# A change to a kernel

A Trainium2 kernel in raw Bass. Each change is traced through the code before it is run; then its result is given, and at the end why.

## The inputs

From the reference program:

~~~python
D_MODEL = 1024
BATCH = 1
SEQ = 128
DEPTH = 1
DEC_BATCH = 1
DEC_SEQ = 1024
PAST_LEN = 128
GRID_W = 64
D_FOURIER = 512
N_FOURIER_GROUPS = 8
FOURIER_GROUP = D_FOURIER // N_FOURIER_GROUPS
D_RWKV = D_MODEL - D_FOURIER
HEAD_SIZE = 64
N_RWKV_HEADS = D_RWKV // HEAD_SIZE
DECAY_LORA = 64
ICLR_LORA = 64
GATE_LORA = 128
D_RWKV_IN = 3 * D_RWKV + 2 * DECAY_LORA + 2 * ICLR_LORA + GATE_LORA
D_IN = D_FOURIER + D_RWKV_IN
D_FF = 2816
N_MOD = 9
RMS_EPS = 1e-6
GN_EPS = 64e-5
kernel_name = 'hybrid_fnet_rwkv7_diffusion_step'
_drawn_inputs = setup_inputs
def setup_inputs(seed: int = 0) -> dict:
    key = jax.random.key(seed)
    ks = jax.random.split(key, 32)
    f32 = jnp.float32
    def nrm(k, shape, s):
        return jax.random.normal(k, shape, f32) * s
    def unif(k, shape, lo, hi):
        return jax.random.uniform(k, shape, f32, lo, hi)
    L = DEPTH
    st_shape = (DEC_BATCH, DEPTH, N_RWKV_HEADS, HEAD_SIZE, HEAD_SIZE)
    return {
        'x_prompt': nrm(ks[0], (BATCH, SEQ, D_MODEL), 1.0),
        'x_sample': nrm(ks[1], (DEC_BATCH, DEC_SEQ, D_MODEL), 1.0),
        'state_fwd': nrm(ks[2], st_shape, 0.5),
        'state_bwd': nrm(ks[3], st_shape, 0.5),
        'c': nrm(ks[4], (DEC_BATCH, D_MODEL), 1.0),
        'c_ctx': nrm(ks[5], (D_MODEL,), 1.0),
        'w_mod': nrm(ks[6], (L, D_MODEL, N_MOD * D_MODEL), 0.5 * D_MODEL ** -0.5),
        'b_mod': nrm(ks[7], (L, N_MOD * D_MODEL), 0.02),
        'norm_g': 1.0 + nrm(ks[8], (L, 3, D_MODEL), 0.05),
        'ffn_w_gate': nrm(ks[9], (L, 2, D_MODEL, D_FF), D_MODEL ** -0.5),
        'ffn_w_up': nrm(ks[10], (L, 2, D_MODEL, D_FF), D_MODEL ** -0.5),
        'ffn_w_down': nrm(ks[11], (L, 2, D_FF, D_MODEL), D_FF ** -0.5),
        'w_in': nrm(ks[12], (L, D_MODEL, D_IN), D_MODEL ** -0.5),
        'shift_mu': unif(ks[13], (L, D_RWKV_IN), 0.2, 0.8),
        'decay_w0': unif(ks[14], (L, 2, D_RWKV), -6.0, -1.0),
        'decay_w2': nrm(ks[15], (L, 2, DECAY_LORA, D_RWKV), 0.5 * DECAY_LORA ** -0.5),
        'iclr_a0': nrm(ks[16], (L, 2, D_RWKV), 0.1),
        'iclr_a2': nrm(ks[17], (L, 2, ICLR_LORA, D_RWKV), 0.5 * ICLR_LORA ** -0.5),
        'gate_g2': nrm(ks[18], (L, GATE_LORA, D_RWKV), GATE_LORA ** -0.5),
        'k_k': 0.85 + nrm(ks[19], (L, D_RWKV), 0.05),
        'k_a': 1.0 + nrm(ks[20], (L, D_RWKV), 0.05),
        'r_k': nrm(ks[21], (L, D_RWKV), 0.1),
        'ln_x_w': 1.0 + nrm(ks[22], (L, D_RWKV), 0.05),
        'ln_x_b': nrm(ks[23], (L, D_RWKV), 0.02),
        'w_out': nrm(ks[24], (L, D_MODEL, D_MODEL), D_MODEL ** -0.5),
        'final_norm': 1.0 + nrm(ks[25], (D_MODEL,), 0.05),
    }
def setup_inputs(seed=0):
    import zlib
    import numpy as np
    out = dict(_drawn_inputs(seed))
    spreads = {}
    factors = {'state_fwd': 8.0, 'state_bwd': 8.0, 'ln_x_w': 8.0, 'ln_x_b': 34.479}
    for name, (base, spread) in spreads.items():
        noise = np.random.default_rng([zlib.crc32(name.encode()), seed]).standard_normal(out[name].shape)
        drawn = base * np.exp(spread * noise) if base else spread * noise
        out[name] = jnp.asarray(drawn.astype(out[name].dtype))
    for name, factor in factors.items():
        out[name] = (out[name] * factor).astype(out[name].dtype)
    return out
~~~

## The kernel

This version passes the check below. Parts that the changes do not touch are left out, as marked.

~~~python
from contextlib import ExitStack
from itertools import count
import numpy as np
import concourse.bass as bass
from concourse import mybir
ALU = mybir.AluOpType
ACT = mybir.ActivationFunctionType
F32 = mybir.dt.float32
F32R = mybir.dt.float32r
BF16 = mybir.dt.bfloat16
P = 128
D = 1024
# ... lines 13 to 17 left out
NC = 3
CW = T // NC
# ... lines 20 to 26 left out
HS = 64
NCH = T // HS
SCH = TS // HS
BI = 16
NZ = 15
DECAY = float(np.exp(-0.5))
RMS_EPS = 1e-6
GN_EPS = 64e-5
PRM = {}
for _name, _n in (("c", 8), ("c_ctx", 8), ("norm_g", 24), ("final_norm", 8), ("shift_mu", 15), ("w0", 8), ("a0", 8),
                  ("k_k", 4), ("k_a", 4), ("r_k", 4), ("ln_w", 4), ("ln_b", 4)):
    PRM[_name] = sum(n for _, n in PRM.values()), _n
NPRM = sum(n for _, n in PRM.values())
C_ID, C_MASK, C_ONE, C_BLK, C_CLS, C_OFF = 0, 128, 384, 512, 640, 644
# ... lines 41 to 63 left out
class Steps:
    def __init__(self, sem, names):
        self.sem, self.names, self.n = sem, list(names), 0
        self.count = {name: i + 1 for i, name in enumerate(self.names)}
        assert len(self.count) == len(self.names)
    def did(self, name, ins):
        assert self.names[self.n] == name, (self.names[self.n], name)
        self.n += 1
        ins.then_inc(self.sem, 1)
    def wait(self, eng, name):
        eng.wait_ge(self.sem, self.count[name])
# ... lines 75 to 77 left out
    def sem(self, name):
        s = self.ctx.enter_context(self.nc.semaphore(name))
        self.sems.append(s)
        return s
# ... lines 82 to 98 left out
def keep_clock(pe, sb, out, columns, n=1):
    for _ in range(n):
        pe.matmul(out[:, 0:columns], sb["cst"][:, C_ID:C_ID + P], sb["cst"][:, 0:columns], start=True, stop=True)
# ... lines 102 to 114 left out
        pe_t = Steps(pe_s, ["prm", "bias"] + [f"x{n}" for n in range(2 * NT)])
        dve_t = Steps(dve_s, ["prm", "bias"] + [f"x{n}" for n in range(0, 2 * NT, 2)])
        act_t = Steps(act_s, [f"x{n}" for n in range(1, 2 * NT, 2)])
# ... lines 118 to 163 left out
                dve_t.did("prm", dve.tensor_copy(sb["prm"][:, :], ps[:, 6, 0:NPRM]))
                pe_t.wait(dve, "bias")
                dve_t.did("bias", dve.tensor_copy(sb["bmod"][:, :], ps[:, 7, 0:NMOD * KD]))
# ... lines 167 to 179 left out
        turned, quad_copied, own, done = st.sem("turned"), st.sem("quad_copied"), st.sem("own"), st.sem("done")
# ... lines 181 to 241 left out
                steps = Steps(done, ["bias", "sc", "g", "h0", "h2"])
                steps.did("bias", dve.tensor_tensor(mod[:, :, :], mod[:, :, :],
                                                    sb["bmod"][:, :].unsqueeze(2).to_broadcast([P, NMOD * KD, 2]), ALU.add))
# ... lines 245 to 251 left out
                    last = dve.tensor_tensor(m, m, sb["prm"][:, at + i * KD:at + (i + 1) * KD].unsqueeze(2)
                                             .to_broadcast([P, KD, 2]), ALU.mult)
# ... lines 254 to 258 left out
        self.sb, self.i, self.h_hi, self.h_lo, self.inv, self.ps, self.stats, self.banks = \
            sb, i, h_hi, h_lo, inv, ps, stats, banks
        self.sq, self.nrm, self.acc = tmp
        self.final = h_lo is None
        self.pe_t = Steps(st.sem("norm_pe"), [f"{n}{c}" for c in range(NC) for n in ("sum", "wide")])
        self.act_t = Steps(st.sem("norm_act"), [
            *self.names("sq", 0, 0, KD), *self.names("sq", 1, 0, KD // 2), "sqrt0", *self.names("sq", 1, KD // 2, KD),
            *self.hi(0, 0, 3), "sqrt1", *self.hi(0, 3, KD),
            *[x for k in range(4) for x in (*self.names("sq", 2, 2 * k, 2 * k + 2), *self.hi(1, k, k + 1))],
            *self.hi(1, 4, 6), "sqrt2", *self.hi(1, 6, KD), *self.hi(2, 0, KD)])
        self.dve_t = Steps(st.sem("norm_dve"), [
            *self.names("acc", 0, 1, KD), *self.names("acc", 1, 1, KD // 2), "ms0", *self.names("acc", 1, KD // 2, KD),
            "inv0", "wide0", *self.chunk(0, 0, 2), "ms1", *self.chunk(0, 2, 4), "inv1", *self.chunk(0, 4, 5), "wide1",
            *self.chunk(0, 5, KD + 1),
            *[x for k in range(4) for x in (*self.names("acc", 2, max(1, 2 * k), 2 * k + 2), *self.chunk(1, k, k + 1))],
            *self.chunk(1, 4, 6), "ms2", *self.chunk(1, 6, 7), "inv2", *self.chunk(1, 7, 8), "wide2",
            *self.chunk(1, 8, KD + 1), *self.chunk(2, 0, KD + 1)])
    @staticmethod
    def names(name, c, first, last):
        return [f"{name}{c}_{k}" for k in range(first, last)]
# ... lines 279 to 322 left out
        inv = self.inv[:, c * NC:(c + 1) * NC]
# ... lines 324 to 354 left out
        cols = slice(c * NC, (c + 1) * NC)
# ... lines 356 to 358 left out
        inv = self.inv[:, c * NC:(c + 1) * NC]
# ... lines 360 to 365 left out
    def dve_head(self, dve):
        self.dve_sums(dve, 0, 1, KD)
        self.dve_sums(dve, 1, 1, KD // 2)
        self.dve_mean(dve, 0)
        self.dve_sums(dve, 1, KD // 2, KD)
        self.dve_inverse(dve, 0)
        self.dve_widen(dve, 0)
# ... lines 373 to 380 left out
        rstd, x = self.ps[:, self.banks[c], 0:CW], self.sb["x"]
# ... lines 382 to 410 left out
    G0, U0, G1, U1, D0, D1 = range(UNITS)
# ... lines 412 to 490 left out
                def split(g, u):
                    act.wait_ge(raw_in[u % RAW], (g * 2 + (u // RAW + 1)) * 16)
                    act.activation(w_hi[:, u, :], raw[:, u % RAW, :], ACT.Copy).then_inc(w_hi_s, 1)
# ... lines 494 to 529 left out
                def split(g, u):
                    dve.wait_ge(w_hi_s, g * UNITS + (u + 1))
                    dve.tensor_tensor(w_lo[:, u, :], raw[:, u % RAW, :], w_hi[:, u, :].bitcast(F32), ALU.subtract)\
                       .then_inc(w_lo_s, 1)
# ... lines 534 to 682 left out
                mt = Steps(mu_s, ["m0", "m1", "m2", "m3", "one", "up", "down"])
# ... lines 684 to 744 left out
        pe_t = Steps(st.sem("pe_s"), ["p0", "p1", "h"] + TOK + ["prompt", "mid"] + [f"{n}{j}" for j in range(NP) for n in "SC"])
        dve_t = Steps(st.sem("dve_s"), ["zero", "first", "e", "o"] + [n for n in TOK if n[0] == "e"] + ["mid"] +
                      [f"{n}{j}" for j in range(NP) for n in ("plus", "minus")])
        act_t = Steps(st.sem("act_s"), ["p0", "p1", "h"] + [n for n in TOK if n[0] == "o"] + ["prompt"] +
                      [f"S{j}" for j in range(NP)])
# ... lines 750 to 855 left out
        act_t = Steps(st.sem("act_s"), ["w0", "w1"] + [f"m{k}" for k in range(KD)] + [f"w{o}" for o in range(2, KD)])
        dve_t = Steps(st.sem("dve_s"), ["w0", "w1"] + [f"m{k}" for k in range(KD)] +
                      [n for o in range(KD) for n in [f"x{o}_{c}" for c in range(NC)] + [f"w{o + 2}"] * (o + 2 < KD)])
        pe_t = Steps(st.sem("pe_s"), [f"o{o}_{c}" for o in range(KD) for c in range(NC)])
# ... lines 860 to 939 left out
        self.reset = sbuf("reset", [P, T], BF16)
        self.w2, self.a2, self.g2 = sbuf("w2", [P, P]), sbuf("a2", [P, P]), sbuf("g2", [P, P])
        self.pp = sbuf("pp", [P, 10])
        self.pn = sbuf("pn", [P, 10])
        self.kk = sbuf("kk", [P, T])
        self.sq = sbuf("sq", [P, T])
        self.bonus = sbuf("bonus", [P, T])
        self.inv = sbuf("inv", [P, 2 * NT])
        self.rkv = sbuf("rkv", [P, 3, T])
        self.ar = sbuf("ar", [P, 2, 2, T])
        self.bk = sbuf("bk", [P, 2, NCH, 2, HS])
        self.gr = sbuf("gr", [P, 2, 2, NCH, 2 * HS])
        self.bt = sbuf("bt", [P, 2, NCH, P])
        self.sv = sbuf("sv", [P, 2, 2, NCH, HS])
        wt = sbuf("wt", [P, 2, 2, NCH, HS])
        self.work = sbuf("work", [P, 6144])
        self.pc = sbuf("pc", [P, 2, NCH])
        self.m = sbuf("m", [P, 2, 2, HS])
        self.mp = sbuf("mp", [P, 2, HS])
        self.m0 = sbuf("m0", [P, 2, HS])
        self.st = sbuf("st", [P, 2, HS])
# ... lines 961 to 964 left out
        self.sw, self.ai = [[w[:, n * T:(n + 1) * T] for n in (m, m + 1)] for m in (0, 2)]
        self.e1, self.e2 = [[g[:, n * T:(n + 1) * T] for n in (m, m + 1)] for m in (4, 6)]
def by_chunk(t):
    return t.rearrange("p (c n) -> p c n", c=NCH)
def reverse(t, d):
    return t[:, ::-1] if d else t
def head_sums(pe, sb, ps, x, tiles=range(NT)):
    for t in tiles:
        last = pe.matmul(ps[:, 2 * t:2 * t + 2], x[:, t * P:(t + 1) * P], sb["cst"][:, C_BLK:C_BLK + P:HS],
                         start=True, stop=True)
    return last
def spread(pe, sb, ps, wide, c):
    for t in range(NC):
        last = pe.matmul(ps[:, t * P:(t + 1) * P], wide[:, (c * NC + t) * P:(c * NC + t + 1) * P],
                         sb["cst"][:, C_ID:C_ID + P], start=True, stop=True)
    return last
# ... lines 981 to 992 stand in the diff
        self.io, self.sb, self.rw, self.zd, self.p, self.ps = io, sb, rw, zd, p, ps
# ... lines 994 to 1007 stand in the diff
        return self.rw.pn[:, PP[name]:PP[name] + 1]
    def sync(self, sp):
        rw, cols = self.rw, bass.ds(self.p * P, P)
        for n in (1, 0, 2):
            sp.dma_start(rw.rkv[:, n, :], self.zd[bass.ds(self.p + NP * n, 1), :, :].rearrange("a p t -> p (a t)"))\
              .then_inc(self.z_in[n], 16)
        for dst, name, sem in ((rw.w2, "decay_w2", self.w_in[0]), (rw.a2, "iclr_a2", self.w_in[1])):
            sp.dma_start(dst[:, :], self.io[name][0].rearrange("d i n -> (d i) n")[:, cols]).then_inc(sem, 16)
    def pe(self, pe, i):
        rw = self.rw
# ... lines 1018 to 1039 left out
    def act(self, act, i):
        rw, t = self.rw, self.act_t
        if i == 0:
            act.wait_ge(self.z_in[1], 16)
            self.dve_t.wait(act, "ka1")
            t.did("kraw", act.activation(rw.kk[:, :], rw.rkv[:, 1, :], ACT.Identity, scale=self.par("k_k")))
            t.wait(act, "kraw")
            t.did("sq", act.activation(rw.sq[:, :], rw.kk[:, :], ACT.Square))
        for name in self.act_names(i):
            if name == "sqrt":
# ... lines 1050 to 1109 stand in the diff
        lora_in, lora_s, ones = st.sem("lora_in"), st.sem("lora_s"), st.sem("ones")
        zeros, zeros_out = st.sem("zeros"), st.sem("zeros_out")
        prep = Prep(st, io, sb, rw, zd, 0, ps)
        with st.block() as block:
# ... lines 1114 to 1139 left out
            def _(dve):
                dve.memset(rw.reset[:, :], 1.0).then_inc(ones, 1)
# ... lines 1142 to 1149 stand in the diff
    inv = rw.mp[:, 0, 0:2 * NT]
    par = lambda n: rw.pp[:, PP[n]:PP[n] + 1]
    with Stage(nc) as st, nc.psum_tensor(fresh("p_ps"), [P, 8, 512], F32) as ps:
        lo, hi = ps[:, 0:3, 0:CW], ps[:, 3:6, 0:CW]
        pe_t = Steps(st.sem("pe_s"), ["mean", "gate", "var", "rstd"])
        dve_t = Steps(st.sem("dve_s"), ["y", "centre", "var", "inv", "wide", "norm", "bonus", "gate"])
        act_t = Steps(st.sem("act_s"), ["sq", "sqrt", "affine"])
# ... lines 1157 to 1200 left out
                dve_t.did("bonus", dve.tensor_tensor(y, y, rw.bonus[:, :], ALU.add))
                pe_t.wait(dve, "gate")
                dve_t.wait(dve, "bonus")
                dve_t.did("gate", dve.tensor_tensor(b3(y), hi, b3(y), ALU.mult))
# ... lines 1205 to 1208 left out
def rw_pair(nc, io, sb, rw, zd, md, nd, ud, utd, p, done, more):
    GC, NU = 3, 6
    NG, NB, LANES = NCH // GC, NCH // NU, 2 * 2 * NCH
    G1 = 2 * NG
    rows_of = [slice(HS * h, HS * h + HS) for h in range(2)]
    work, ident = rw.work, sb["cst"][:, C_ID:C_ID + P]
    rkv = rw.rkv[:, :, :].rearrange("p n t -> p (n t)")
# ... lines 1216 to 1223 left out
    at = rw.bk[:, :, :, 0, :]
    y, yb, rows = rw.y[:, :], work[:, 2 * T:3 * T], rw.kk[:, :]
    cols = lambda t, c: t[:, c * CW:(c + 1) * CW]
    norm_inv = rw.mp[:, 0, 0:2 * NT]
    par = lambda n: rw.pp[:, PP[n]:PP[n] + 1]
    order = [list(range(SCH, NCH)) + list(range(SCH)), list(range(NCH - 1, SCH - 1, -1)) + list(range(SCH - 1, -1, -1))]
    NPC = NCH - SCH
    SD = [(i, d) for i in range(NCH) for d in range(2)]
# ... lines 1232 to 1238 stand in the diff
    jobs += many("u", 0, 0, 2 * NB) + many("f", 1, 0, NB) + many("z", 1, 0, NB) + many("y", 0, 0, NB) + post("gate", NC)
    jobs += many("b", 1, 0, NG) + many("w", 1, 0, NB) + many("a", 1, 0, NB) + many("q", 1, 0, NB) + many("rkk", 0, 0, NC)
    jobs += many("x", 1, 0, NB) + many("u", 1, 0, 2 * NB) + many("y", 1, 0, NB)
    name = lambda k, d, n: f"{k}{d}_{n}"
    on_act = lambda k, d, n: k in ("n", "v", "s", "b", "a", "z", "f", "q", "y") or k == "u" and n % 2 == 0
# ... lines 1244 to 1261 stand in the diff
    act_names += act_of("u", 0) + act_of("f", 1) + act_of("z", 1) + names("affine", 0, 0, NC * done) + act_of("y", 0)
    act_names += act_of("b", 1) + act_of("a", 1) + act_of("q", 1) + act_of("u", 1) + act_of("y", 1)
    with Stage(nc) as st, nc.psum_tensor(fresh("g_ps"), [P, 8, 512], F32) as ps:
        pe_t = Steps(st.sem("pe_s"), [name(*job) for job in jobs])
        dve_t = Steps(st.sem("dve_s"), dve_names)
        act_t = Steps(st.sem("act_s"), act_names)
        pool_t = Steps(st.sem("pool_s"), ["zero", "one"])
        n_out, n_in, u_out, u_in, t_out, t_in = ([st.sem(f"{n}{d}") for d in range(2)]
# ... lines 1270 to 1280 stand in the diff
            if on_act(k, d, n):
# ... lines 1282 to 1284 left out
        with st.block() as block:
            @block.sync
            def _(sp):
# ... lines 1288 to 1318 left out
                if done:
                    pe_t.wait(sp, name("gate", 0, NC - 1))
                sp.dma_start(rw.g2[:, :], io["gate_g2"][0][:, bass.ds(p * P, P)]).then_inc(g_in, 16)
                if done:
                    dve_t.wait(sp, name("gate", 0, NC - 1))
                    sp.dma_start(md[bass.ds(p + (NP - 1), 1), :, :].rearrange("a p t -> p (a t)"), y).then_inc(y_out, 16)
                if more:
                    pe_t.wait(sp, name("x", 1, NB - 1))
                    dve_t.wait(sp, name("rkk", 0, NC - 1))
# ... lines 1328 to 1336 stand in the diff
                    sp.wait_ge(u_in[d], 16)
# ... lines 1338 to 1343 left out
            def _(pool):
                both = work[0:LANES, 2 * T + 1024:2 * T + 2048]
# ... lines 1346 to 1361 left out
            def _(pe):
# ... lines 1363 to 1368 left out
                def pair(k, d, q, count, one):
                    for j in range(count):
                        for h in range(2):
                            ins = one(ps[:, bank[k, d, 2 * q + h], :], rows_of[h], h, q * count + j, j)
                            if j == count - 1:
                                pe_t.did(name(k, d, 2 * q + h), ins)
                for n, (k, d, q) in enumerate(jobs):
# ... lines 1376 to 1437 left out
                    elif k == "y":
                        copied(pe, "x", d, q)
# ... lines 1440 to 1449 stand in the diff
                    elif k == "rstd":
                        dve_t.wait(pe, "wide")
# ... lines 1452 to 1455 left out
                for job in jobs[-8:]:
                    copied(pe, *job)
# ... lines 1458 to 1465 stand in the diff
                    spe_t.did(f"S{i}_{d}", last)
                def m_part(i, d):
# ... lines 1468 to 1500 stand in the diff
                six = out.rearrange("p (c n) -> p c n", c=NU)
                cs = slice(q * NU, (q + 1) * NU)
# ... lines 1503 to 1532 left out
            def _(dve):
                did = dve_t.did
                def ends(d):
                    act_t.wait(dve, f"P{d}")
                    did(f"pc{d}", dve.tensor_copy(rw.pc[:, d, :], rw.e1[d][:, 0 if d else HS - 1::HS]))
                def read(d):
                    start = slice(HS - 1, HS) if d else slice(0, 1)
                    here, before = (slice(0, HS - 1), slice(1, HS)) if d else (slice(1, HS), slice(0, HS - 1))
                    a, k = by_chunk(rw.ar[:, d, 0, :]), by_chunk(rw.kk[:, :])
                    did(f"first{d}", dve.tensor_copy(a[:, :, start], k[:, :, start]))
                    did(f"A{d}", dve.tensor_tensor(a[:, :, here], k[:, :, here], by_chunk(rw.e1[d])[:, :, before], ALU.mult))
                def write(d, n):
                    if n == 0:
                        act_t.wait(dve, f"iP{d}")
                    did(f"{'BK'[n]}{d}", dve.tensor_tensor(rw.bk[:, d, :, n, :], rw.bk[:, d, :, n, :], by_chunk(rw.e2[d]), ALU.mult))
                def receive(d):
                    did(f"R{d}", dve.tensor_tensor(rw.ar[:, d, 1, :], rw.rkv[:, 0, :], rw.e1[d], ALU.mult))
                def outside(d):
                    mask = sb["cst"][:, C_OFF + d * HS:C_OFF + (d + 1) * HS].unsqueeze(1).to_broadcast([P, NU, HS])
                    for q in range(NB):
                        act_t.wait(dve, name("n", d, q))
                        did(name("n", d, q), dve.tensor_tensor(
                            noff[d][:, q * NU:(q + 1) * NU, :],
                            ps[:, bank["n", d, q], 0:NU * HS].rearrange("p (c n) -> p c n", c=NU), mask, ALU.mult))
                def masked(d, q):
                    g, h = divmod(q, 2)
                    pe_t.wait(dve, name("g", d, q))
                    mask = sb["cst"][:, C_MASK + d * P:C_MASK + (d + 1) * P].unsqueeze(1).to_broadcast([P, GC, P])
                    did(name("g", d, q), dve.tensor_tensor(
                        rw.gr[:, d, h, g * GC:(g + 1) * GC, :],
                        ps[:, bank["g", d, q], 0:GC * P].rearrange("p (c n) -> p c n", c=GC), mask, ALU.mult))
                def invert(d, a, b):
                    for r in range(a, b):
# ... lines 1566 to 1573 left out
                        rows, cs = (slice(j + 1, BI), slice(0, j + 1)) if d else (slice(0, j), slice(j, BI))
# ... lines 1575 to 1583 left out
                def product(k, d):
                    for q in range(NB):
                        pe_t.wait(dve, name(k, d, q))
                        xs = x[d][:, q * NU:(q + 1) * NU, :]
                        did(name(k, d, q), dve.tensor_tensor(
                            xs, xs, ps[:, bank[k, d, q], 0:NU * HS].rearrange("p (c n) -> p c n", c=NU),
                            ALU.subtract if k == "w" else ALU.add))
# ... lines 1591 to 1617 stand in the diff
                receive(1)
                if done:
                    for c in range(NC):
                        did(name("mean", 0, c), dve.scalar_tensor_tensor(cols(y, c), out_of("mean", c), -1.0 / HS, cols(y, c),
                                                                         ALU.mult, ALU.add))
# ... lines 1623 to 1636 left out
                if done:
                    act_t.wait(dve, "sqrt")
                    did("inv", dve.reciprocal(norm_inv, norm_inv))
                    dve_t.wait(dve, "inv")
# ... lines 1641 to 1646 stand in the diff
                        act_t.wait(dve, name("affine", 0, c))
                        did(name("bonus", 0, c), dve.tensor_tensor(cols(y, c), cols(y, c), cols(rw.bonus, c), ALU.add))
                    for c in range(NC):
# ... lines 1650 to 1655 stand in the diff
                inner(1)
                if done:
                    act_t.wait(dve, name("affine", 0, NC - 1))
                did("pp", dve.tensor_copy(rw.pp[:, :], rw.pn[:, :]))
# ... lines 1660 to 1680 stand in the diff
                    for job in jobs:
                        if job[:2] == (k, d) and on_act(*job):
# ... lines 1683 to 1690 stand in the diff
                drain("s", 0)
# ... lines 1692 to 1695 left out
                if done:
                    for c in range(NC):
                        dve_t.wait(act, name("mean", 0, c))
# ... lines 1699 to 1706 left out
                if done:
                    for c in range(NC):
                        dve_t.wait(act, name("rstd", 0, c))
                        act_t.did(name("affine", 0, c), act.activation(cols(y, c), cols(y, c), ACT.Identity, bias=par("ln_b"),
                                                                       scale=par("ln_w")))
# ... lines 1712 to 1715 left out
                drain("u", 1)
# ... lines 1717 to 1736 stand in the diff
        nd, ud, utd = ([nc.dram_tensor(f"{n}_dram{d}", [P * T + HS], F32).ap() for d in range(2)] for n in ("n", "u", "ut"))
# ... lines 1738 to 1743 left out
def mixer(nc, io, sb, zd, md, xd):
    with nc.sbuf_tensor("mx_u", [P, NP, T], F32) as u:
        with nc.sbuf_tensor("h1_hi", [P, KD, T], F32R) as h_hi, nc.sbuf_tensor("h1_lo", [P, KD, T], F32R) as h_lo:
            project_stage(nc, io, sb, h_hi, h_lo, zd, u)
        fourier_stage(nc, io, sb, u, md, xd)
def out_stage(nc, io, sb, y):
    with Stage(nc) as st, nc.psum_tensor("ou_ps", [P, 8, 512], F32) as ps, nc.sbuf_tensor("ou_y", [P, 4, D], F32) as rows, \
            nc.sbuf_tensor("ou_n", [P, 3, T], F32) as tmp, nc.sbuf_tensor("ou_inv", [P, NT], F32) as inv:
# ... lines 1752 to 1795 left out
def program(nc, io, upto=99):
    with ExitStack() as ctx:
# ... lines 1798 to 1801 left out
        zd = nc.dram_tensor("z_dram", [NZ, P, T], F32).ap()
        md = nc.dram_tensor("mixed_dram", [KD, P, T], F32).ap()
        xd = nc.dram_tensor("x_dram", [KD, P, T], F32).ap()
        with nc.sbuf_tensor("x", [P, KD, T], F32) as x:
# ... lines 1806 to 1808 left out
            with nc.sbuf_tensor("h0_hi", [P, KD, T], F32R) as h_hi, nc.sbuf_tensor("h0_lo", [P, KD, T], F32R) as h_lo:
# ... lines 1810 to 1812 left out
        with nc.sbuf_tensor("x_again", [P, KD, T], F32) as x:
            sb["x"] = x
            output_stage(nc, io, sb, md, xd)
            if upto >= 3:
                with nc.sbuf_tensor("h2_hi", [P, KD, T], F32R) as h_hi, nc.sbuf_tensor("h2_lo", [P, KD, T], F32R) as h_lo:
# ... lines 1818 to 1836 left out
~~~

## The check

Each version is built for the chip and then run in the instruction-level simulator with its race detector on. The run must end, and the outputs must be finite and agree with the reference within bounds. A version can fail by a data race, a semaphore race, a deadlock, NaN or inf, wrong values, a read of memory that it has not written, or a refusal by the build. The simulator fills memory that was never written with NaN and refuses most reads of bytes that still belong to an earlier tile.

## Change 1, to the kernel above

~~~diff
--- before.py
+++ after.py
@@ -981,12 +981,14 @@
 def widen(eng, wide, inv):
     return eng.tensor_copy(wide.rearrange("p (u n) -> p u n", n=HS), inv[:, :].unsqueeze(2).to_broadcast([P, 2 * NT, HS]))
 PP = {n: i for i, n in enumerate(("w0_0", "w0_1", "a0_0", "a0_1", "k_k", "k_a", "r_k", "ln_w", "ln_b", "one_ka"))}
-PREP_PE = {1: ("ss_0", "a0_0"), 2: ("ss_1", "a0_1"), 3: ("ss_2", "a0_2"), 4: ("a1_0", ), 5: ("a1_1", ), 6: ("a1_2", ),
-           7: ("kk_0", ), 8: ("kk_1", ), 9: ("kk_2", ), 10: ("w0_0", ), 11: ("w0_1", ), 12: ("w0_2", ),
-           13: ("w1_0", ), 14: ("w1_1", ), 15: ("w1_2", )}
-PREP_ACT = {4: ("sqrt", ), 5: ("kda0", ), 7: ("kda1", )}
-PREP_DVE = {1: ("ss_0", ), 2: ("ss_1", ), 3: ("ss_2", ), 5: ("inv", "wide"), 6: ("kd0", ), 8: ("kk_0", "kd1"), 9: ("kk_1", ),
-            10: ("kk_2", ), 11: ("ak0", ), 12: ("ak1", ), 13: ("kds", ), 14: ("rkk", ), 15: ("scan0", ), 16: ("scan1", )}
+PREP_PE = {0: ("a0_0", ), 1: ("a0_1", ), 2: ("ss_0", "ss_1"), 3: ("ss_2", ), 4: ("a0_2", ), 5: ("w0_0", ), 6: ("w0_1", ),
+           7: ("kk_0", ), 8: ("kk_1", ), 9: ("kk_2", ), 10: ("w0_2", ), 11: ("a1_0", ), 12: ("a1_1", ), 13: ("a1_2", ),
+           14: ("w1_0", ), 15: ("w1_1", ), 16: ("w1_2", )}
+PREP_ACT = {2: ("kda0_0", ), 3: ("kda0_1", ), 4: ("sqrt", ), 6: ("kda0_2", ), 13: ("kda1_0", ), 14: ("kda1_1", ), 15: ("kda1_2", )}
+PREP_DVE = {3: (("ss_0", "ss_1"), ("kd0_0", )), 4: (("ss_2", ), ("kd0_1", )), 5: ((), ("inv", )), 6: (("wide", ), ()),
+            7: (("kd0_2", ), ("scan0_0", )), 8: (("kk_0", ), ("scan0_1", )), 9: (("kk_1", ), ()), 10: (("kk_2", ), ("ak0_0", )),
+            11: (("ak0_1", ), ("scan0_2", )), 12: (("ak0_2", ), ()), 13: (("ak1_0", ), ()), 14: (("kd1_0", ), ("ak1_1", )),
+            15: (("kd1_1", ), ("ak1_2", )), 16: (("kd1_2", ), ("scan1_0", )), 17: (("scan1_1", ), ("scan1_2", ))}
 class Prep:
     ITEMS = [name for i in sorted(PREP_PE) for name in PREP_PE[i]]
     def __init__(self, st, io, sb, rw, zd, p, ps):
@@ -994,14 +996,14 @@
         self.z_in, self.w_in = [st.sem(f"z_in{n}") for n in range(3)], [st.sem(f"w_in{n}") for n in range(2)]
         self.pe_t = Steps(st.sem("prep_pe"), self.ITEMS)
         self.act_t = Steps(st.sem("prep_act"), ["kraw", "sq"] + [x for i in range(NCH) for x in self.act_names(i)])
-        self.dve_t = Steps(st.sem("prep_dve"), ["pn", "ka1"] + [x for i in range(NCH) for x in self.dve_names(i)])
+        self.dve_t = Steps(st.sem("prep_dve"), ["pn", "ka1"] + [x for i in range(NCH) for slot in range(2) for x in self.dve_names(i, slot)])
     def items(self, i):
         return list(PREP_PE.get(i, ()))
     def act_names(self, i):
         out = [x for x in self.items(i) if x[0] in "wa"]
         return out + list(PREP_ACT.get(i, ()))
-    def dve_names(self, i):
-        return list(PREP_DVE.get(i, ()))
+    def dve_names(self, i, slot):
+        return list(PREP_DVE.get(i, ((), ()))[slot])
     def of(self, name):
         return (self.act_t if name[0] in "wa" else self.dve_t)
     def par(self, name):
@@ -1050,60 +1052,54 @@
                 self.dve_t.wait(act, "ss_2")
                 t.did(name, act.activation(rw.inv[:, :], rw.inv[:, :], ACT.Sqrt))
             elif name.startswith("kda"):
-                d = int(name[-1])
-                t.wait(act, f"a{d}_{NC - 1}")
-                t.did(name, act.activation(rw.bk[:, d, :, 1, :], by_chunk(rw.ai[d]), ACT.Identity, bias=self.par("one_ka"),
-                                           scale=self.par("k_a")))
+                d, c = int(name[3]), int(name[-1])
+                cs = slice(c * NCH // NC, (c + 1) * NCH // NC)
+                t.wait(act, f"a{d}_{c}")
+                t.did(name, act.activation(rw.bk[:, d, cs, 1, :], by_chunk(rw.ai[d])[:, cs], ACT.Identity,
+                                           bias=self.par("one_ka"), scale=self.par("k_a")))
             else:
                 d, c = int(name[1]), int(name[-1])
                 self.pe_t.wait(act, name)
                 dst = (rw.sw if name[0] == "w" else rw.ai)[d]
                 t.did(name, act.activation(dst[:, c * CW:(c + 1) * CW], self.ps[:, self.ITEMS.index(name) % 2, 0:CW],
                                            ACT.Sigmoid, bias=self.par(f"{name[0]}0_{d}")))
-    def dve(self, dve, i):
+    def dve_head(self, dve):
+        at, t = PRM["w0"][0], self.dve_t
+        t.did("pn", dve.tensor_copy(
+            self.rw.pn[:, 0:9].unsqueeze(2),
+            self.sb["prm"][:, at:at + 36].rearrange("p (n f) -> p n f", f=4)[:, :, bass.ds(self.p, 1)]))
+        t.wait(dve, "pn")
+        t.did("ka1", dve.tensor_scalar(self.par("one_ka"), self.par("k_a"), -1.0, 1.0, ALU.mult, ALU.add))
+    def dve(self, dve, i, slot):
         rw, t = self.rw, self.dve_t
-        if i == 0:
-            at = PRM["w0"][0]
-            t.did("pn", dve.tensor_copy(
-                rw.pn[:, 0:9].unsqueeze(2),
-                self.sb["prm"][:, at:at + 36].rearrange("p (n f) -> p n f", f=4)[:, :, bass.ds(self.p, 1)]))
-            t.wait(dve, "pn")
-            t.did("ka1", dve.tensor_scalar(self.par("one_ka"), self.par("k_a"), -1.0, 1.0, ALU.mult, ALU.add))
-        for name in self.dve_names(i):
-            d = int(name[-1]) if name[-1].isdigit() else None
-            if name.startswith("ss"):
+        for name in self.dve_names(i, slot):
+            kind, c = name.split("_") if "_" in name else (name, "0")
+            c, d = int(c), int(kind[-1]) if kind[-1].isdigit() else None
+            cols, cs = slice(c * CW, (c + 1) * CW), slice(c * NCH // NC, (c + 1) * NCH // NC)
+            if kind == "ss":
                 self.pe_t.wait(dve, name)
-                cols = slice(d * 2 * NC, (d + 1) * 2 * NC)
-                ins = dve.tensor_scalar(rw.inv[:, cols], self.ps[:, self.ITEMS.index(name) % 2, cols], 1e-24, None, ALU.max)
-            elif name == "inv":
+                six = slice(c * 2 * NC, (c + 1) * 2 * NC)
+                ins = dve.tensor_scalar(rw.inv[:, six], self.ps[:, self.ITEMS.index(name) % 2, six], 1e-24, None, ALU.max)
+            elif kind == "inv":
                 self.act_t.wait(dve, "sqrt")
                 ins = dve.reciprocal(rw.inv[:, :], rw.inv[:, :])
-            elif name == "wide":
+            elif kind == "wide":
                 t.wait(dve, "inv")
                 ins = widen(dve, rw.sq[:, :], rw.inv)
-            elif name.startswith("kk_"):
+            elif kind == "kk":
                 self.pe_t.wait(dve, name)
-                cols = slice(d * CW, (d + 1) * CW)
                 ins = dve.tensor_tensor(rw.kk[:, cols], self.ps[:, self.ITEMS.index(name) % 2, 0:CW], rw.kk[:, cols], ALU.mult)
-            elif name.startswith("kd") and d is not None:
-                self.act_t.wait(dve, f"kda{d}")
-                ins = dve.tensor_tensor(rw.bk[:, d, :, 1, :], rw.bk[:, d, :, 1, :], by_chunk(rw.rkv[:, 1, :]), ALU.mult)
-            elif name.startswith("ak"):
-                t.wait(dve, f"kk_{NC - 1}")
-                self.act_t.wait(dve, f"a{d}_{NC - 1}")
-                ins = dve.tensor_tensor(rw.bk[:, d, :, 0, :], by_chunk(rw.ai[d]), by_chunk(rw.kk[:, :]), ALU.mult)
-            elif name.startswith("scan"):
-                t.wait(dve, f"ak{d}")
-                self.act_t.wait(dve, f"w{d}_{NC - 1}")
-                ins = dve.tensor_tensor_scan(reverse(rw.ai[d], d), rw.reset[:, :], reverse(rw.sw[d], d), 0.0, ALU.mult, ALU.add)
-            elif name == "kds":
-                t.wait(dve, "kd1")
-                dve.wait_ge(self.z_in[0], 16)
-                self.pe_t.wait(dve, f"kk_{NC - 1}")
-                ins = dve.tensor_tensor(by_chunk(rw.sq[:, :]), rw.bk[:, 0, :, 1, :], rw.bk[:, 1, :, 1, :], ALU.add)
+            elif kind[:2] == "kd":
+                self.act_t.wait(dve, f"kda{d}_{c}")
+                ins = dve.tensor_tensor(rw.bk[:, d, cs, 1, :], rw.bk[:, d, cs, 1, :], by_chunk(rw.rkv[:, 1, :])[:, cs], ALU.mult)
+            elif kind[:2] == "ak":
+                t.wait(dve, f"kk_{c}")
+                self.act_t.wait(dve, f"a{d}_{c}")
+                ins = dve.tensor_tensor(rw.bk[:, d, cs, 0, :], by_chunk(rw.ai[d])[:, cs], by_chunk(rw.kk[:, :])[:, cs], ALU.mult)
             else:
-                t.wait(dve, "kds")
-                ins = dve.scalar_tensor_tensor(rw.sq[:, :], rw.sq[:, :], self.par("r_k"), rw.rkv[:, 0, :], ALU.mult, ALU.mult)
+                self.act_t.wait(dve, f"w{d}_{c}")
+                ins = dve.tensor_tensor_scan(reverse(rw.sw[d][:, cols], d), rw.reset[:, 0:CW], reverse(rw.sw[d][:, cols], d), 0.0,
+                                             ALU.mult, ALU.add)
             t.did(name, ins)
 def rw_first(nc, io, sb, rw, zd, cleared):
     with Stage(nc) as st, nc.psum_tensor(fresh("f_ps"), [P, 2, 512], F32) as ps:
@@ -1142,8 +1138,10 @@
                 dve.wait_ge(ones, 1)
                 dve.memset(rw.reset[:, ::HS], 0.0).then_inc(ones, 1)
                 dve.wait_ge(ones, 2)
+                prep.dve_head(dve)
                 for i in range(NCH):
-                    prep.dve(dve, i)
+                    for slot in range(2):
+                        prep.dve(dve, i, slot)
 def rw_last(nc, sb, rw, md, p):
     y, yb, wide, c2 = rw.y[:, :], rw.work[:, 2 * T:3 * T], rw.work[:, 0:T], rw.work[:, T:2 * T]
     b3 = lambda t: t.rearrange("p (c n) -> p c n", c=NC)
@@ -1232,7 +1230,7 @@
     old = lambda i, d: rw.m0[:, d, :] if i == NPC else rw.m[:, i % 2, d, :]
     many = lambda k, d, a, b: [(k, d, q) for q in range(a, b)]
     post = lambda k, n: many(k, 0, 0, n) if done else []
-    jobs = many("n", 0, 0, NB) + many("g", 0, 0, 8) + many("n", 1, 0, NB) + many("g", 0, 8, G1) + many("v", 0, 0, NG)
+    jobs = many("n", 0, 0, NB) + many("n", 1, 0, NB) + many("g", 0, 0, G1) + many("v", 0, 0, NG)
     jobs += [("s", 0, 0)] + many("b", 0, 0, NG) + many("a", 0, 0, NB) + many("z", 0, 0, NB) + post("mean", NC)
     jobs += many("f", 0, 0, NB) + many("g", 1, 0, 2) + many("w", 0, 0, NB) + many("g", 1, 2, 6) + many("q", 0, 0, NB)
     jobs += post("var", 1) + many("g", 1, 6, 10) + many("x", 0, 0, NB) + many("g", 1, 10, G1) + post("rstd", NC)
@@ -1244,18 +1242,18 @@
     on_dve = lambda k, d, n: k in ("n", "g", "w", "x", "mean", "var", "rstd", "gate", "rkk") or k == "u" and n % 2 == 1
     names = lambda k, d, a, b: [name(*job) for job in many(k, d, a, b)]
     inv_of = lambda d, a, b: [f"{k}{d}_{r}" for r in range(a, b) for k in ("times", "minus")]
-    share = [(BI - 1) * n // 8 for n in range(9)]
+    share = [(BI - 1) * n // 4 for n in range(5)]
     act_of = lambda k, d: [name(*job) for job in jobs if job[:2] == (k, d) and on_act(*job)]
     odd = lambda d: [name("u", d, n) for n in range(1, 2 * NB, 2)]
-    dve_names = ["y"] * done + ["pc0", "first0", "A0", "B0", "K0", "R0"] + names("n", 0, 0, NB) + ["pc1", "first1", "A1", "B1"]
-    dve_names += names("g", 0, 0, 4)
-    for n in range(8):
-        dve_names += inv_of(0, share[n], share[n + 1]) + [name("g", 0, 4 + n)]
-    dve_names += ["t0"] + names("n", 1, 0, NB) + inv_of(1, 0, BI - 1) + ["t1", "K1", "R1"]
+    dve_names = ["y"] * done + ["pc0", "first0", "A0", "B0", "pc1", "first1", "A1", "B1", "K0", "R0"]
+    dve_names += names("n", 0, 0, NB) + names("n", 1, 0, NB) + names("g", 0, 0, 8)
+    for n in range(4):
+        dve_names += inv_of(0, share[n], share[n + 1]) + [name("g", 0, 8 + n)]
+    dve_names += ["t0"] + inv_of(1, 0, BI - 1) + ["t1", "K1", "R1"]
     dve_names += names("mean", 0, 0, NC * done) + names("g", 1, 0, 2) + names("w", 0, 0, NB) + names("g", 1, 2, 6)
     dve_names += names("var", 0, 0, done) + names("g", 1, 6, 10) + names("x", 0, 0, NB) + names("g", 1, 10, G1)
-    dve_names += ["inv", "wide"] * done + names("rstd", 0, 0, NC * done) + odd(0) + names("bonus", 0, 0, NC * done)
-    dve_names += names("gate", 0, 0, NC * done) + names("w", 1, 0, NB) + names("rkk", 0, 0, NC) + names("x", 1, 0, NB) + odd(1)
+    dve_names += ["inv", "wide"] * done + names("rstd", 0, 0, NC * done) + ["rk0"] + odd(0) + names("bonus", 0, 0, NC * done)
+    dve_names += names("gate", 0, 0, NC * done) + names("w", 1, 0, NB) + ["rk1"] + names("rkk", 0, 0, NC) + names("x", 1, 0, NB) + odd(1)
     dve_names += ["pp"]
     act_names = ["P0", "iP0", "P1", "iP1"] + act_of("n", 0) + act_of("n", 1) + act_of("v", 0) + act_of("s", 0) + act_of("b", 0)
     act_names += act_of("a", 0) + act_of("z", 0) + act_of("f", 0) + names("sq", 0, 0, NC * done) + act_of("q", 0) + ["sqrt"] * done
@@ -1270,11 +1268,11 @@
                                                  for n in ("n_out", "n_in", "u_out", "u_in", "t_out", "t_in"))
         y_out, s_in, g_in, out_s = st.sem("y_out"), st.sem("s_in"), st.sem("g_in"), st.sem("out_s")
         bank = {job: n % 8 for n, job in enumerate(jobs)}
-        spe_t = Steps(st.sem("spe_s"), [x for i in range(NCH) for x in (f"S{i}_0", f"S{i}_1", f"M{i}_0", f"M{i}_1", f"Y{i}_0", f"Y{i}_1")]
-                      + ["st0", "st1"])
+        spe_t = Steps(st.sem("spe_s"), [x for i in range(NCH) for x in (f"S{i}_0", f"S{i}_1", *[f"Y{i - 1}"] * (i > 0), f"M{i}",
+                                                                  *["st"] * (i == NPC + 1))] + [f"Y{NCH - 1}"])
         sdve_t = Steps(st.sem("sdve_s"), ["zero"] + [x for i in range(NCH) for x in
                                                      [f"S{i}_0", f"S{i}_1"] + [f"M{i}_0", f"M{i}_1"]])
-        sact_t = Steps(st.sem("sact_s"), [f"Y{i}_{d}" for i, d in SD] + ["st0", "st1"])
+        sact_t = Steps(st.sem("sact_s"), [x for i in range(NCH) for x in [f"Y{i}"] + ["st"] * (i == NPC)])
         spool_t = Steps(st.sem("spool_s"), [f"mp{i}_{d}" for i, d in SD])
         prep = Prep(st, io, sb, rw, zd, p + 1, ps[:, 6:8, :]) if more else None
         def copied(eng, k, d, n):
@@ -1328,9 +1326,9 @@
                     prep.sync(sp)
                     for sem in prep.z_in + prep.w_in:
                         sp.wait_ge(sem, 16)
+                sact_t.wait(sp, "st")
                 for d, key in enumerate(("state_f", "state_b")):
-                    sact_t.wait(sp, f"st{d}")
-                    sp.dma_start(io[key][0, 0, bass.ds(p * 2, 2), :, :].rearrange("h v k -> (h v) k"), rw.mp[:, d, :])\
+                    sp.dma_start(io[key][0, 0, bass.ds(p * 2, 2), :, :].rearrange("h v k -> (h v) k"), rw.m0[:, d, :])\
                       .then_inc(out_s, 16)
                 for d in range(2):
                     sp.wait_ge(t_in[d], 16)
@@ -1440,10 +1438,10 @@
                         copied(pe, "a", d, q)
                         last = heads(out, q, lambda rows, h, c: at[rows, d, c, :], lambda rows, h, c: x[d][rows, c, :])
                     elif k in ("mean", "rkk"):
-                        if k == "mean":
-                            dve_t.wait(pe, "y")
-                        last = pe.matmul(out[:, 0:CW], sb["cst"][:, C_BLK:C_BLK + P], cols(y if k == "mean" else rw.sq, q),
-                                         start=True, stop=True)
+                        dve_t.wait(pe, "y" if k == "mean" else "rk1")
+                        for x_ in (y, ) if k == "mean" else (rw.sq, rw.kk):
+                            last = pe.matmul(out[:, 0:CW], sb["cst"][:, C_BLK:C_BLK + P], cols(x_, q),
+                                             start=x_ is not rw.kk, stop=x_ is not rw.sq)
                     elif k == "var":
                         act_t.wait(pe, name("sq", 0, NC - 1))
                         last = head_sums(pe, sb, out, rows)
@@ -1458,8 +1456,6 @@
                 def s_part(i, d):
                     c = order[d][i]
                     sdve_t.wait(pe, f"M{i - 1}_{d}" if i else "zero")
-                    if i:
-                        sact_t.wait(pe, f"Y{i - 1}_{d}")
                     for h in range(2):
                         last = pe.matmul(ps[0:HS, 2 * d + h, 0:HS], rw.ar[rows_of[h], d, 0, c * HS:(c + 1) * HS],
                                          old(i, d)[rows_of[h]], start=True, stop=True)
@@ -1468,33 +1464,45 @@
                     c = order[d][i]
                     sdve_t.wait(pe, f"S{i}_{d}")
                     for h in range(2):
-                        last = pe.matmul(ps[rows_of[h], 4 + d, 0:HS], rw.bt[:, d, c, HS * h:HS * h + HS],
+                        last = pe.matmul(ps[rows_of[h], 4, d * HS:(d + 1) * HS], rw.bt[:, d, c, HS * h:HS * h + HS],
                                          rw.sv[:, d, h, c, :], start=True, stop=True)
-                    spe_t.did(f"M{i}_{d}", last)
-                def y_part(i, d):
-                    c = order[d][i]
-                    for h in range(2):
-                        pe.matmul(ps[rows_of[h], 2 * d + h, HS:2 * HS], rw.sv[:, d, h, c, :], rw.gr[:, d, h, c, HS:2 * HS],
-                                  start=True, stop=False)
-                    for h in range(2):
-                        last = pe.matmul(ps[rows_of[h], 2 * d + h, HS:2 * HS], old(i, d)[rows_of[h]],
-                                         rw.ar[rows_of[h], d, 1, c * HS:(c + 1) * HS], start=False, stop=True)
-                    spe_t.did(f"Y{i}_{d}", last)
+                    if d:
+                        spe_t.did(f"M{i}", last)
+                def y_part(i):
+                    if i:
+                        sact_t.wait(pe, "st" if i == NPC + 1 else f"Y{i - 1}")
+                    out = lambda d, h: ps[rows_of[h], 5, d * HS:(d + 1) * HS]
+                    for d in range(2):
+                        c = order[d][i]
+                        for h in range(2):
+                            pe.matmul(out(d, h), old(i, d)[rows_of[h]], rw.ar[rows_of[h], d, 1, c * HS:(c + 1) * HS],
+                                      start=d == 0, stop=False)
+                    for d in range(2):
+                        c = order[d][i]
+                        for h in range(2):
+                            last = pe.matmul(out(d, h), rw.sv[:, d, h, c, :], rw.gr[:, d, h, c, HS:2 * HS], start=False, stop=d == 1)
+                    spe_t.did(f"Y{i}", last)
                 for i in range(NCH):
                     for d in range(2):
                         s_part(i, d)
-                    keep_clock(pe, sb, ps[:, 4, P:3 * P], 2 * P, 2 if i < 4 else 1)
-                    for part in (m_part, y_part):
-                        for d in range(2):
-                            part(i, d)
-                    if more:
+                    if i:
+                        y_part(i - 1)
+                    else:
+                        keep_clock(pe, sb, ps[:, 4, P:3 * P], 2 * P, 2)
+                    for d in range(2):
+                        m_part(i, d)
+                    if i == NPC + 1:
+                        sact_t.wait(pe, f"Y{NPC}")
+                        for h in range(2):
+                            for d in range(2):
+                                last = pe.matmul(ps[rows_of[h], 5, 2 * P + d * HS:2 * P + (d + 1) * HS], rw.st[rows_of[h], d, :],
+                                                 ident[rows_of[h], rows_of[h]], start=True, stop=True)
+                        spe_t.did("st", last)
+                    if more and prep.items(i):
                         prep.pe(pe, i)
-                for d in range(2):
-                    sact_t.wait(pe, f"Y{NCH - 1}_{d}")
-                    for h in range(2):
-                        last = pe.matmul(ps[rows_of[h], 2 * d + h, HS:2 * HS], rw.st[rows_of[h], d, :],
-                                         ident[rows_of[h], rows_of[h]], start=True, stop=True)
-                    spe_t.did(f"st{d}", last)
+                    else:
+                        keep_clock(pe, sb, ps[:, 6 + i % 2, :], 2 * P)
+                y_part(NCH - 1)
             def finish(eng, tr, k, d, q, copy, neg):
                 pe_t.wait(eng, name(k, d, q))
                 out = ps[:, bank[k, d, q], 0:GC * P]
@@ -1591,27 +1599,32 @@
                 def out_of(k, c):
                     pe_t.wait(dve, name(k, 0, c))
                     return ps[:, bank[k, 0, c], 0:CW]
+                def both(d):
+                    if d == 1 and done:
+                        pe_t.wait(dve, name("rstd", 0, NC - 1))
+                    dve_t.wait(dve, f"R{d}")
+                    did(f"rk{d}", dve.scalar_tensor_tensor(by_chunk((rw.sq, rw.kk)[d][:, :]), by_chunk(rw.ar[:, d, 1, :]),
+                                                           rw.pn[:, PP["r_k"]:PP["r_k"] + 1], rw.bk[:, d, :, 1, :],
+                                                           ALU.mult, ALU.mult))
                 def inner(d):
                     for q in range(1, 2 * NB, 2):
                         finish(dve, dve_t, "u", d, q, dve.tensor_copy, lambda o, i: dve.tensor_scalar(o, i, -1.0, None, ALU.mult))
                 if done:
                     did("y", dve.tensor_tensor(y, y, yb, ALU.add))
-                ends(0)
-                read(0)
-                write(0, 0)
+                for d in range(2):
+                    ends(d)
+                    read(d)
+                    write(d, 0)
                 write(0, 1)
                 receive(0)
-                outside(0)
-                ends(1)
-                read(1)
-                write(1, 0)
+                for d in range(2):
+                    outside(d)
+                for n in range(8):
+                    masked(0, n)
                 for n in range(4):
-                    masked(0, n)
-                for n in range(8):
                     invert(0, share[n], share[n + 1])
-                    masked(0, 4 + n)
+                    masked(0, 8 + n)
                 turn(0)
-                outside(1)
                 invert(1, 0, BI - 1)
                 turn(1)
                 write(1, 1)
@@ -1641,6 +1654,7 @@
                     did("wide", widen(dve, rows, norm_inv))
                     for c in range(NC):
                         did(name("rstd", 0, c), dve.tensor_tensor(cols(y, c), out_of("rstd", c), cols(y, c), ALU.mult))
+                both(0)
                 inner(0)
                 if done:
                     for c in range(NC):
@@ -1650,6 +1664,7 @@
                         dve_t.wait(dve, name("bonus", 0, c))
                         did(name("gate", 0, c), dve.tensor_tensor(cols(y, c), out_of("gate", c), cols(y, c), ALU.mult))
                 product("w", 1)
+                both(1)
                 for c in range(NC):
                     did(name("rkk", 0, c), dve.tensor_tensor(cols(rw.bonus, c), out_of("rkk", c), cols(rw.rkv[:, 2, :], c), ALU.mult))
                 product("x", 1)
@@ -1660,21 +1675,24 @@
                 sdve_t.did("zero", dve.memset(rw.m[:, 0, :, :], 0.0))
                 if more:
                     dve_t.wait(dve, "pp")
+                    prep.dve_head(dve)
                 for i in range(NCH):
                     for d in range(2):
                         c = order[d][i]
                         spe_t.wait(dve, f"S{i}_{d}")
                         sdve_t.did(f"S{i}_{d}", dve.tensor_tensor(rw.sv[0:HS, d, :, c, :], ps[0:HS, 2 * d:2 * d + 2, 0:HS],
                                                                   rw.gr[0:HS, d, :, c, 0:HS], ALU.add))
+                    if more:
+                        prep.dve(dve, i, 0)
                     for d in range(2):
                         c = order[d][i]
                         new = rw.st[:, d, :] if i == NPC - 1 else rw.m[:, (i + 1) % 2, d, :]
-                        spe_t.wait(dve, f"M{i}_{d}")
+                        spe_t.wait(dve, f"M{i}")
                         spool_t.wait(dve, f"mp{i}_{d}")
-                        sdve_t.did(f"M{i}_{d}", dve.scalar_tensor_tensor(new, ps[:, 4 + d, 0:HS], rw.pc[:, d, c:c + 1],
+                        sdve_t.did(f"M{i}_{d}", dve.scalar_tensor_tensor(new, ps[:, 4, d * HS:(d + 1) * HS], rw.pc[:, d, c:c + 1],
                                                                         rw.mp[:, d, :], ALU.mult, ALU.add))
                     if more:
-                        prep.dve(dve, i)
+                        prep.dve(dve, i, 1)
             @block.scalar
             def _(act):
                 def drain(k, d):
@@ -1683,8 +1701,8 @@
                             finish(act, act_t, *job, lambda o, i: act.activation(o, i, ACT.Copy),
                                    lambda o, i: act.activation(o, i, ACT.Copy, scale=-1.0))
                 for d in range(2):
-                    act_t.did(f"P{d}", act.activation(rw.e1[d], rw.ai[d], ACT.Exp, scale=-DECAY))
-                    act_t.did(f"iP{d}", act.activation(rw.e2[d], rw.ai[d], ACT.Exp, scale=DECAY))
+                    act_t.did(f"P{d}", act.activation(rw.e1[d], rw.sw[d], ACT.Exp, scale=-DECAY))
+                    act_t.did(f"iP{d}", act.activation(rw.e2[d], rw.sw[d], ACT.Exp, scale=DECAY))
                 drain("n", 0)
                 drain("n", 1)
                 drain("v", 0)
@@ -1717,20 +1735,21 @@
                 drain("y", 1)
                 if done:
                     act.wait_ge(y_out, 16)
-                for i, d in SD:
-                    c = order[d][i]
-                    spe_t.wait(act, f"Y{i}_{d}")
-                    for h in range(2):
-                        last = act.activation((y, yb)[d][rows_of[h], c * HS:(c + 1) * HS], ps[rows_of[h], 2 * d + h, HS:2 * HS], ACT.Copy)
-                    sact_t.did(f"Y{i}_{d}", last)
-                    if more and d:
-                        prep.act(act, i)
-                for d in range(2):
-                    spe_t.wait(act, f"st{d}")
-                    sdve_t.wait(act, f"M{NCH - 1}_{d}")
-                    for h in range(2):
-                        last = act.activation(rw.mp[rows_of[h], d, :], ps[rows_of[h], 2 * d + h, HS:2 * HS], ACT.Copy)
-                    sact_t.did(f"st{d}", last)
+                if more:
+                    prep.act(act, 0)
+                for i in range(NCH):
+                    spe_t.wait(act, f"Y{i}")
+                    for d in range(2):
+                        c = order[d][i]
+                        last = act.activation((y, yb)[d][:, c * HS:(c + 1) * HS], ps[:, 5, d * HS:(d + 1) * HS], ACT.Copy)
+                    sact_t.did(f"Y{i}", last)
+                    if i == NPC:
+                        spe_t.wait(act, "st")
+                        for d in range(2):
+                            last = act.activation(rw.m0[:, d, :], ps[:, 5, 2 * P + d * HS:2 * P + (d + 1) * HS], ACT.Copy)
+                        sact_t.did("st", last)
+                    if more and i + 1 < NCH:
+                        prep.act(act, i + 1)
 def rwkv(nc, io, sb, zd, md):
     with ExitStack() as ctx:
         rw = Rwkv(nc, ctx)
~~~

### Trace

1. Inventory, in diff order.
- PREP tables: the items are reordered, and `kda`, `kd`, `ak` and `scan` are split in three. `kds` and `rkk` are dropped, and DVE work gets two slots per step.
- `Prep.act`/`Prep.dve`: column thirds of `bk`, `ai` and `kk`. The scan now runs in place on `rw.sw`. `dve_head` is split off.
- `rw_first`: head, then two slots per trip.
- `jobs`/`dve_names`: `n1` moves ahead of `g0`, the shares become quarters, `rk0`/`rk1` are added.
- `spe_t`/`sact_t`: one `Y{i}`, one `M{i}`, one `st`.
- sync: the state goes out of `rw.m0`, not `rw.mp`.
- `rkk`: sums two matmuls, over `sq` and `kk`.
- PE recurrence: M in bank 4, Y in bank 5, `st` in bank 5 columns 256:384. `keep_clock` goes to bank `6 + i % 2` when there are no prep items.
- DVE: `both`, new order, slots around M. ACT: `P`/`iP` read `sw`, Y is drained per step, `st` goes to `m0`.

2. Sizes. The inputs give T = 128 + 1024 = 1152. So NCH = 18, SCH = 2, NPC = 16, CW = 384, NB = 3, NG = 6, G1 = 12. One third is 6 chunks, so `c * NCH // NC` gives 0, 6, 12.

3. Is the in-place scan right? The data for direction 1 is reversed within a third, and `reset[:, 0:CW]` has zeros at 0, 64, ..., 320. Both 384 and its mirror are chunk aligned, so splitting carries nothing across a reset. Output element j lands where data element j was read, an exact overlap. `P{d}` and `iP{d}` now read `sw`, matching the new destination. `ai` stays sigmoid output, so `ak` needs no order against the scan.

4. Is `rk` the same number? `ar[:, d, 1]` is r·e1 and `bk[:, d, :, 1]` is k·e2 after `K{d}`. With e1 = exp(-DECAY·s) and e2 = exp(DECAY·s) the product is r·k up to rounding. The two matmuls use start on `sq` and stop on `kk`, so they sum both directions. `kk` as `rows` is read by the `rstd` matmuls, and `both(1)` waits `name("rstd", 0, NC - 1)`. Whether an unseen alias overwrites `bk` slot 1 is in left-out lines.

5. Job order: n0 = 0..2, n1 = 3..5, g0 = 6..17, v = 18..23. Bank reuse is eight back: g0_8 (14) needs g0_0 (6), which `masked` drains first. v_5 (23) needs g0_9, drained after the second quarter of inversion. DVE issues B1 before `outside`, so n1 can be fed. No cycle appears. `noff` placement is left out.

6. Step counters. `spe_t` for i = 0 is S0_0, S0_1, M0. For i = 1 it is S1_0, S1_1, Y0, M1. For i = 17 it is S, S, Y16, M17, st, then Y17. PE issues exactly that. `sact_t` runs Y0..Y16, st, Y17, and ACT matches. `sdve_t` is unchanged and DVE still issues S,S,M,M.

7. Y accumulation in bank 5. d = 0, h = 0 has start on partitions 0:64, and h = 1 has start on 64:128. The PSUM page of the Trainium skill says this clears the whole bank's bits on the written quadrants. The d = 1 matmuls then find clear bits in columns 64:128 and overwrite. The `sv` matmuls add everywhere. `start=True` on `st` comes after `sact_t.wait(pe, f"Y{NPC}")`, with no Y group open, and y_part(17) waits "st".

8. State buffers. M{i} on DVE overwrites m[(i+1)%2], which y_part(i-1) reads. DVE waits `M{i}`, issued after Y{i-1} on PE, and matmuls complete in program order. ACT writes `m0` after spe "st". PE has by then passed M16, which waited mp16, and has issued y_part(16). Ordered.

9. M and S banks. DVE reads bank 4 only after `M{i}`, signalled at d = 1. PE rewrites it after S{i+1}_0, which DVE issues after both M reads of step i. S banks 0..3 are rewritten only after M{i-1}_d. These hold.

10. Prep items and banks. ITEMS: a0_0 0, a0_1 1, ss_0 2, ss_1 3, ss_2 4, a0_2 5, w0_0 6, w0_1 7, kk_0..2 8..10, w0_2 11, a1_0..2 12..14, w1_0 15, w1_1 16, w1_2 17. With `ps[:, 6:8, :]`, parity 0 is bank 6 and parity 1 is bank 7. First trip: a0_0 goes to bank 6 at i = 0. Middle: kk_2 (10) goes to bank 6 at i = 9. Last: w1_2 (17) goes to bank 7 at i = 16.

11. Can `keep_clock` hit a bank still being read? With `more` true, `prep.items(i)` is nonempty for 0..16 and empty at 17. So at i = 17 PE runs `keep_clock(pe, sb, ps[:, 6 + i % 2, :], 2 * P)`, writing bank 7 columns 0:256. ACT reads w1_2 from bank 7 columns 0:384 in `prep.act(act, 16)`.

12. What orders that read before that write? ACT's order is Y15, signal, prep.act(16), then Y16. PE at i = 17 waits as follows:
- s_part: `M16_d` on DVE.
- y_part(16): `sact_t.wait(pe, "Y15")`, signalled before prep.act(16).
- m_part: `S17_d` on DVE.
- st: `sact_t.wait(pe, f"Y{NPC}")`, that is, Y16.

The last one needs care: `if i == NPC + 1` is i = 17, and it stands before the `keep_clock` branch. ACT signals Y16 after prep.act(16).

13. So a first suspicion of a race fails. Engine ACT is strict FIFO, and Y16's activation follows w1_2's in issue. Is that completion order? ACT's queue is in-order and the Y16 increment fires on completion of an instruction behind the w1_2 read. That closes bank 7 through `sact_t.wait(pe, f"Y{NPC}")`.

14. The pair without `more` uses `keep_clock` in banks 6 and 7 throughout. `for job in jobs[-8:]: copied(pe, *job)` precedes it, and nothing else uses those banks in the loop.

15. Slot cycles. dve(3,0) waits ss_0 and ss_1, given at PE i = 2. dve(4,0) waits ss_2 from i = 3. ACT sqrt in act(4) waits ss_2, and dve(5,1) waits sqrt. kk_0 on PE at 7 needs `wide`, from slot (6,0). ak0_0 at (10,1) follows kk_0. kd1_2 at (16,0) waits kda1_2 from act(15). scan1_2 at (17,1) waits w1_2 from act(16), which precedes ACT's wait for "st". PE's st needs only Y16 and M17. No cycle.

16. Prep against the pair's leftovers. act(0) overwrites `kk` and `sq`, last read by the rkk matmuls. It waits z_in[1], whose DMA waits PE x1_2, later than rkk in `jobs`. `rw.pn` is rewritten by `dve_head` after "pp", after both `rk` reads. `kd0_0` reads `rkv[:, 1]`; kda0_0 follows kraw on ACT, which waited z_in[1]. z_in[0] is no longer waited by DVE prep, which no longer reads `rkv[:, 0]`. Sync waits every z_in and w_in.

17. Does dropping `rkk` in `rw_first` leave the first pair's `receive(0)` unguarded on `rkv[:, 0]`? The removed `dve.wait_ge(self.z_in[0], 16)` was DVE's own. The hidden sync lines of `rw_first` may wait as the pair does; the stage boundary is also unseen. The visible pair stage waits all of them.

18. State output: sync waits "st", then DMAs `rw.m0[:, d, :]`. The transposes put v on partitions and k on columns, as before. Next use of `m0` is behind left-out lines, with `out_s` available there.

19. Weighing. No printed line yields a failure. The riskiest access is the i = 17 `keep_clock` into bank 7, closed by the Y16 wait before "st". Remaining risk lies in unseen aliases of `noff`, `sq` and `bk`. The forecast is a pass.

Verdict before the run: it passes the check (chance of passing: 77 in 100).

### Result

The version failed with a data race.

~~~text
PsumBankConflict: PSUM bank conflict (core 0): PE WRITE(g_ps1) and the earlier Activation READ(g_ps1) both use PSUM bank 7, partitions 0-31, and nothing orders them: the earlier instruction is Activation instruction #590 and engine PE is only synchronized with Activation instructions through #589.
Prior Instruction I-6802 : ACT Activation wait:S[prep_pe]>=18 out=[dt.float32@rw_wt_set+1920:[[4608, 128], [1, 384]]] in=[dt.float32@g_ps1_set+3584:[[4096, 128], [1, 384]], dt.float32@rw_pn_set+1:[[10, 128], [1, 1]], 1, 0] func=ActivationFunctionType.Sigmoid  update:S[prep_act]++1
Current Instruction I-6054 :  PE Matmult out=[dt.float32@g_ps1_set+3584:[[4096, 128], [1, 256]]] in=[dt.float32@cst_set:[[772, 128], [1, 256]], dt.float32@cst_set:[[772, 128], [1, 128]]] start_tensor_calc=True stop_tensor_calc=True tile_size=(128, 128) tile_position=(0, 0) 
~~~

## Trying a fix

The message sets a PE write of 256 columns in bank 7, offset 3584, against the Activation read of 384 columns that waits `S[prep_pe]>=18`. That is `w1_2`, the eighteenth item, index 17. The write is `keep_clock` at i = 17. ACT runs Y15, `prep.act(16)`, Y16; PE holds Y15 through `y_part(16)`, so #589 is likely Y15's second copy. The wait on `Y{NPC}` would cover #590 only with NPC = 16. `TS` is left out; it is likely 1024, giving SCH = 16, NPC = 2 and `st` at i = 3. The new `6 + i % 2` bank set this off. A repair needs a bank whose reader is ordered: bank 6, last read as `w1_1` before Y15. Flipping parity adds no wait.

~~~diff
--- before.py
+++ after.py
@@ -1502,5 +1502,5 @@
                         prep.pe(pe, i)
                     else:
-                        keep_clock(pe, sb, ps[:, 6 + i % 2, :], 2 * P)
+                        keep_clock(pe, sb, ps[:, 7 - i % 2, :], 2 * P)
                 y_part(NCH - 1)
             def finish(eng, tr, k, d, q, copy, neg):
~~~

At i = 17 the write goes to bank 6. Its last reader, `w1_1` in `prep.act(15)`, comes before Y15, which PE has already waited for; earlier DVE readers are older still. Without `more`, both banks are free after the `jobs[-8:]` waits, so parity is indifferent. No count or wait changes. The remaining risk is a second fault in later pairs, the `done` path or left-out lines that this stop hid; a pass is more likely. Chance of passing: 80 in 100.

The patched version passed the check.

The run confirms that the parity flip removes the reported conflict and that no second fault shows in the check; the patched version was not run on a chip. It cures the fault: bank 6 was last read as `w1_1`, before Y15, which PE awaits. It adds no wait and gives up nothing of the change. A PE wait for `w1_2` before the write would also do. `TS` was a guess at a left-out line, marked likely. The place of #589 follows from printed lines: `prep.act(16)` holds `w1_2` alone, so the instruction before #590 on ACT is Y15's second copy.

## Why change 1 failed

The rule is in the message and in the Trainium skill's PSUM page: a PE write and an ACT read of one bank and quadrant need an order, even where their bytes differ. The Y16 signal, which stands behind the read on ACT, is first awaited in the final y_part, after the write. Before the change, keep_clock in the recurrence used bank 4 only, which the prep items never touch.

On a chip. The chip is exposed too: overlap in time raises PSUM_COLLISION, and a late read takes overwritten columns. How often is not run.

The trace in hindsight. Steps 11 and 12 found the exact pair, then step 12 closed it with "The last one needs care: `if i == NPC + 1` is i = 17". That rests on step 2, "SCH = 2" and "NPC = 16", which no printed line gives.

The printed code points the other way. The first NPC chunks start from `dve.memset(rw.m[:, 0, :, :], 0.0)` and end in `rw.st`, the state sent out; `m0` then starts the rest. That fits a prompt from zero (SEQ = 128, 2 chunks) followed by the sample from its given state (DEC_SEQ = 1024, 16 chunks).

Step 13 argues ACT's order correctly but leans on that wait, which PE does not make at trip 17. Steps 6, 7, 8 and 15 place `st` at trip 17, and step 8 puts mp16 and y_part(16) before the `m0` write. Step 15 also says that act(16) precedes ACT's wait for "st"; with NPC = 2 that wait comes at i = 2, long before act(16). Redone with NPC = 2, the other counters and orders still hold, and no cycle appears. Step 19 repeats the false closing wait. The patched version passed with every wait unchanged, which fits this.

To carry over. When dummy matmuls are moved into PSUM banks that another engine drains, find the last drain before each such write and the exact trip of the wait that covers it, deriving every constant in that trip's condition from how the code uses it.
